# A change to a kernel

A Trainium2 kernel in Tile for eight cores. Each change is traced through the code before it is run; then its result is given, and at the end why.

## The inputs

From the reference program:

~~~python
D_MODEL = 1024
BATCH = 1
SEQ = 256
DEPTH = 2
CHUNK = 64
EPS = 1e-6
F_MIN = 1e-6
DKA = 128
HA = D_MODEL // DKA
WA = HA * DKA
HB = 8
DKB = D_MODEL // HB
DVB = 2 * DKB
WB_QK = HB * DKB
WB_V = HB * DVB
ROPE_BASE = 10000.0
RET_GN_EPS = 1e-5
NC = 64
HC = D_MODEL // NC
WC = HC * NC
W_LORA = 64
A_LORA = 64
RWKV_GN_EPS = 64e-5
C_SHIFT = 3 * WC + 2 * W_LORA + 2 * A_LORA
IN_SIZES = (WA, WA, WA, WA, WA,
            WB_QK, WB_QK, WB_V, WB_V,
            C_SHIFT, WC,
            3 * D_MODEL)
IN_OFFSETS = tuple(int(v) for v in np.cumsum(IN_SIZES)[:-1])
N_IN = int(sum(IN_SIZES))
kernel_name = "hybrid_hgrn2_retention_rwkv7_bidir"
_first_inputs = setup_float32
_narrow_inputs = setup_float32
~~~

The reference program's inputs, by name, type and shape, before any split over the cores:

~~~text
x: bfloat16 [1, 256, 1024]
norm_g: bfloat16 [2, 1024]
w_in: bfloat16 [2, 1024, 18688]
hgrn_lb_logits: bfloat16 [2, 2, 1024]
hgrn_norm_g: bfloat16 [2, 8, 128]
ret_norm_g: bfloat16 [2, 8, 256]
ret_norm_b: bfloat16 [2, 8, 256]
rwkv_mu: bfloat16 [2, 2, 3328]
rwkv_w0: bfloat16 [2, 2, 1024]
rwkv_w_lora_b: bfloat16 [2, 2, 64, 1024]
rwkv_a0: bfloat16 [2, 2, 1024]
rwkv_a_lora_b: bfloat16 [2, 2, 64, 1024]
rwkv_k_k: bfloat16 [2, 1024]
rwkv_k_a: bfloat16 [2, 1024]
rwkv_r_k: bfloat16 [2, 1024]
rwkv_ln_g: bfloat16 [2, 16, 64]
rwkv_ln_b: bfloat16 [2, 16, 64]
w_branch_a: bfloat16 [2, 1024, 1024]
w_branch_b: bfloat16 [2, 2048, 1024]
w_branch_c: bfloat16 [2, 1024, 1024]
w_out: bfloat16 [2, 1024, 1024]
final_norm_g: bfloat16 [1024]
~~~

## The kernel

This version passes the check below. Parts that the changes do not touch are left out, as marked.

~~~python
import numpy as np
from concourse import mybir
import concourse.bass as bass
A = mybir.AluOpType
F = mybir.ActivationFunctionType
BF = mybir.dt.bfloat16
F32 = mybir.dt.float32
U16 = mybir.dt.uint16
D = 1024
T = 256
OFF_A = 0
OFF_B = 5120
# ... lines 13 to 16 left out
GRP = [list(range(8))]
# ... lines 18 to 39 left out
    for li, hs in enumerate((16, 8)):
# ... lines 41 to 58 left out
def kernel(tc, ins, outs):
    nc = tc.nc
    V_, S_, G_, PE_ = nc.vector, nc.scalar, nc.gpsimd, nc.tensor
# ... lines 62 to 65 left out
    with es:
        cp = es.enter_context(tc.sbuf_pool(name="cp", bufs=1))
# ... lines 68 to 73 left out
        def sb(shape, dt=BF, tag=None, pool=None):
            uid[0] += 1
            return (pool or sp).tile(list(shape), dt, name=f"{tag}_{uid[0]}", tag=tag)
# ... lines 77 to 79 left out
        def ps(shape, dt=F32):
            return _ps(pc_, "pc", shape, dt)
        def psa(shape, dt=F32):
            return _ps(pa_, "pa", shape, dt)
        def psj(shape, dt=F32):
            return _ps(pj, "pj", shape, dt)
# ... lines 86 to 106 left out
        x_tok = sb([128, 2, 1024], BF, "T2")
# ... lines 108 to 112 left out
                        t=sb([128, 8, 384], BF, "wt", wp), b=sb([128, 8, 512], BF, "wb", wp),
# ... lines 114 to 156 left out
        W = [weight_tiles(), None]
        wl0 = weight_loads(0, W[0])
        def const(name, dt, shape, eng=None):
# ... lines 160 to 166 left out
        def vload(name, src, n, k=1):
# ... lines 168 to 173 left out
        ident = const("ident", BF, [128, 128])
# ... lines 175 to 195 left out
        bones = const("bones", BF, [128, 128])
# ... lines 197 to 202 left out
        for nm in ("rwkv_ln_g", "rwkv_ln_b", "hgrn_norm_g"):
# ... lines 204 to 207 left out
        vload("ngo", ins["norm_g"][:, own], 2)
# ... lines 209 to 215 left out
        dret = sb([128, 512], BF, "k_dret", cp)
        nc.sync.dma_start(out=dret[:], in_=dtab[ds(pid * 128, 128), :])
        next(wl0)
        fgb = sb([128, 128], BF, "fgb", cp)
        nc.gpsimd.dma_start(out=fgb[:], in_=ins["final_norm_g"][own].partition_broadcast(128))
        x_mine = sb([128, 2, 128], BF, "x_mine", cp)
        nc.sync.dma_start(out=x_mine[:], in_=xr[:, :, own])
        for _ in wl0:
            pass
        ones = sb([128, 128], BF, "ones", cp)
        V_.memset(ones[:], 1.0)
        onesf = sb([128, 256], F32, "onesf", cp)
        V_.memset(onesf[:], 1.0)
        epst = {}
        for i, e in enumerate((1e-6, 1e-5, 64e-5, 1e-12, 1.0)):
            t = sb([128, 1], F32, f"eps{i}", cp)
            V_.memset(t[:], e)
            epst[e] = t
        Pt = sb([128, 5, 258], BF, "Pt", cp)
        V_.memset(Pt[:], 0.0)
        pfc = sb([128, 2, 258], F32, "pfc", cp)
        V_.memset(pfc[:], 0.0)
        pfa = sb([128, 2, 258], F32, "pfa", cp)
        G_.memset(pfa[:], 0.0)
        NT0_ = sb([128, 2, 4, 64], BF, "NTZ", cp)
        G_.memset(NT0_[:], 0.0)
        SK = [sb([128, 2, 4, 64], BF, f"SK{k}", cp) for k in range(3)]
        for k in range(3):
            G_.memset(SK[k][:], 0.0)
        smk = sb([128, 6, 2, 32], BF, "smk", cp)
        G_.memset(smk[:], 0.0)
        N0 = sb([128, 2, 4, 64], BF, "NZ", cp)
# ... lines 248 to 256 stand in the diff
            t = sb(src.shape, F32, tag)
            act(t[:], src, F.Ln, bias=epst[eps][:], scale=scale)
            act(dst, t[:], F.Exp, scale=-0.5)
        wz = sb([128, 256], BF, "wz", cp)
        V_.memset(wz[:], 0.0)
        def warm(n, rhs):
            t = ps([128, 256])
            for _ in range(n):
                PE_.matmul(t[:], lhsT=wz[:, 0:128], rhs=rhs, start=True, stop=True)
        warm(15, wz[:])
        ss0 = sb([128, 2], F32, "ss0")
        scr = sb([128, 1024], BF, "T3")
        scr2 = sb([128, 1024], BF, "T1")
        act(scr[:], x_tok[:, 0, :], F.Square, accum_out=ss0[:, 0:1])
        V_.scalar_tensor_tensor(scr2[:], x_tok[:, 1, :], 1.0, x_tok[:, 1, :], A.mult, A.mult, accum_out=ss0[:, 1:2])
        rs0 = sb([128, 2], F32, "rs0")
        rsqrt(rs0[:], ss0[:], 1.0 / D, 1e-6)
        table("sigmoid_and_others")
        dgr = sb([128, 2, 128], BF, "dgr")
        for b in range(2):
            V_.tensor_scalar(dgr[:, b, :], ident[:], rs0[:, b:b + 1], None, A.mult)
        vec = sb([128, 20, 16], F32, "vec", cp)
        def vprep(s0, s1, n):
            vps = psa([128, s1 - s0, n], BF)
            for s in range(s0, s1):
                PE_.transpose(vps[:, s - s0, :], rows[0:n, s, :], ident[0:n, 0:n])
            V_.tensor_copy(vec[:, s0:s1, 0:n], vps[:])
        def vc(name, off=0):
            i = vidx[name]
            return vec[:, i, off:off + 1]
        vprep(0, 1, 16)
        hT = sb([128, 8, 256], BF, "hT")
        for kk in range(8):
            tp = ps([128, 256])
            for b in range(2):
                PE_.matmul(tp[:, b * 128:(b + 1) * 128], lhsT=x_tok[:, b, kk * 128:(kk + 1) * 128], rhs=dgr[:, b, :], start=True, stop=True)
            if kk % 2:
                V_.tensor_scalar(hT[:, kk, :], tp[:], vc("ng", kk), None, A.mult)
            else:
                S_.activation(hT[:, kk, :], tp[:], F.Copy, scale=vc("ng", kk))
        vprep(1, 6, 4)
        vprep(6, 8, 4)
        muc = sb([128, 5, 2], F32, "muc", cp)
        mv = vec[:, 1:6, 0:4].rearrange("p i (l d) -> p i l d", l=2)
        V_.tensor_add(muc[:].unsqueeze(3), mv[:, :, :, 0:1], mv[:, :, :, 1:2])
        V_.tensor_scalar(muc[:], muc[:], -1.0, 1.0, A.mult, A.add)
        na0 = sb([128, 4], F32, "na0", cp)
        V_.tensor_scalar(na0[:], vec[:, vidx["rwkv_a0"], 0:4], -1.0, None, A.mult)
        dg = [sb([128, 5, 3, 128], BF, f"dg{l}", cp) for l in range(2)]
        def make_dg(l, eng):
            for i in (3, 4, 1, 0, 2):
                eng.tensor_scalar(dg[l][:, i, 0, :], ident[:], muc[:, i, l:l + 1], None, A.mult)
                eng.tensor_scalar(dg[l][:, i, 1, :], ident[:], vc(f"mu{i}", 2 * l), None, A.mult)
                eng.tensor_scalar(dg[l][:, i, 2, :], ident[:], vc(f"mu{i}", 2 * l + 1), None, A.mult)
        make_dg(0, V_)
        make_dg(1, G_)
        HP = [slice(0, 64), slice(64, 128)]
        rest = {}
        def late_consts():
# ... lines 316 to 318 left out
            lbv = sb([128, 2, 2], F32, "lbv", cp)
            oml = sb([128, 2, 2], F32, "oml", cp)
            noml = sb([128, 2, 2], F32, "noml", cp)
            fml = sb([128, 2, 2], F32, "fml", cp)
            V_.memset(lbv[:], 0.0)
            lbd = sb([128, 2], F32, "lbd", cp)
            V_.tensor_sub(lbd[:], vec[:, lbl, 2:4], vec[:, lbl, 0:2])
            act(lbv[:, 1, :], lbd[:], F.Sigmoid)
            V_.tensor_scalar(oml[:], lbv[:], -1.0, 1.0, A.mult, A.add)
            V_.tensor_scalar(noml[:], lbv[:], 1.0, -1.0, A.mult, A.add)
            V_.tensor_scalar(fml[:], lbv[:], -1.0, 1e-6, A.mult, A.add)
            nka = sb([128, 2], F32, "nka", cp)
            V_.tensor_scalar(nka[:], vec[:, vidx["rwkv_k_a"], 0:2], -1.0, None, A.mult)
            idb = sb([128, 64], BF, "idb", cp)
            for h in range(2):
                V_.tensor_copy(idb[HP[h], :], ident[HP[h], HP[h]])
            swp = sb([128, 128], BF, "swp", cp)
            V_.tensor_copy(swp[:, 0:64], ident[:, 64:128])
            V_.tensor_copy(swp[:, 64:128], ident[:, 0:64])
            rest.update(lbv=lbv, oml=oml, noml=noml, fml=fml, nka=nka, swp=swp, idb=idb)
# ... lines 339 to 349 stand in the diff
            w = W[l]
# ... lines 351 to 359 stand in the diff
                    yield 131
            def shift(dst, i):
                PE_.matmul(dst, lhsT=dg[l][:, i, 0, :], rhs=Pt[:, i, 1:257], start=True, stop=False)
                PE_.matmul(dst, lhsT=dg[l][:, i, 1, :], rhs=Pt[:, i, 0:256], start=False, stop=False)
                PE_.matmul(dst, lhsT=dg[l][:, i, 2, :], rhs=Pt[:, i, 2:258], start=False, stop=True)
            def gate_part(k, sp_, i0):
                n = len(sp_)
                b = psj([128, n, 256])
                for j, (g, c0) in enumerate(sp_):
                    yield from projg(b[:, j, :], w[g], c0)
                gx = sb([128, n, 256], BF, f"gx{k % 2}")
# ... lines 371 to 374 left out
                gt = sb([128, n, 256], BF, f"gate{k}")
# ... lines 376 to 378 left out
                for j in range(n):
                    gate[i0 + j] = gt[:, j, :]
            def a_level(s, cv_, QK, X):
# ... lines 382 to 385 left out
                ref = cv[:, :, :, 0, s - 1:s].to_broadcast([128, 2, nb, s])
                G_.tensor_tensor(dv[:, :, :, 0, :], ref, cv[:, :, :, 0, :], A.subtract)
                G_.tensor_tensor(dv[:, :, :, 1, :], cv[:, :, :, 1, :], ref, A.subtract)
# ... lines 389 to 397 left out
                X[s] = xt
            def upto(g, n):
                for _ in range(n):
                    c_ = next(g, None)
                    if c_ is None:
                        return
                    yield c_
            def background():
                oml, noml, fml, lbv = (rest[k] for k in ("oml", "noml", "fml", "lbv"))
                b1 = psj([128, 2, 256])
                yield from projg(b1[:, 0, :], w["a"], 128)
                yield from projg(b1[:, 1, :], w["a"], 256)
# ... lines 410 to 415 left out
                V_.tensor_scalar(xa[:, 0:2, :], b1[:], -40.0, None, A.max)
                sig(slice(0, 2))
                b2 = psj([128, 256])
# ... lines 419 to 431 left out
                X = {}
# ... lines 433 to 514 left out
                mb = psj([128, 2, 256])
                for e in range(2):
                    PE_.matmul(mb[:, 0, :], lhsT=ones[:], rhs=obs[:, e, :], start=e == 0, stop=e == 1)
                    yield 131
                cb = sb([128, 2, 256], BF, "cenb")
                for e in range(2):
                    V_.scalar_tensor_tensor(cb[:, e, :], mb[:, 0, :], -1.0 / 256, obs[:, e, :], A.mult, A.add)
                sqb = sb([128, 2, 256], BF, "sqb")
                S_.activation(sqb[:], cb[:], F.Square)
                GB = sb([128, 2, 256], BF, "GB")
                HB = sb([128, 2, 256], BF, "HB")
                for e in range(2):
                    V_.tensor_scalar(GB[:, e, :], gate[1 + e], vc(f"ret_norm_g{e}", l), None, A.mult)
                    V_.tensor_scalar(HB[:, e, :], gate[1 + e], vc(f"ret_norm_b{e}", l), None, A.mult)
                V_.tensor_tensor(GB[:], cb[:], GB[:], A.mult)
                GA = sb([128, 256], BF, "GA")
                V_.tensor_scalar(GA[:], gate[0], vc("hgrn_norm_g", l), None, A.mult)
                ST = psa([128, 2, 256])
                x128 = X[128]
# ... lines 534 to 536 left out
                for s in (64, 32):
                    for n in range(128 // s):
                        o = 2 * s * n
                        b, po = o // 128, o % 128
                        lo, hi = slice(o, o + s), slice(o + s, o + 2 * s)
                        PE_.matmul(ST[po:po + s, b, hi], lhsT=X[s][:, 0, lo], rhs=X[s][:, 0, hi], start=True, stop=True, tile_position=(0, po))
                        PE_.matmul(ST[po + s:po + 2 * s, b, lo], lhsT=X[s][:, 1, hi], rhs=X[s][:, 1, lo], start=True, stop=True, tile_position=(0, po + s))
                    yield 220
                yield from upto(g2, 4)
                for g in range(8):
                    q, b = g % 4, g // 4
                    qs = slice(32 * q, 32 * q + 32)
                    PE_.matmul(ST[qs, b, 32 * g:32 * g + 32], lhsT=ident[qs, qs], rhs=dsum[qs, b, :], start=True, stop=True, tile_position=(32 * q, 32 * q))
                yield 220
                stb = sb([128, 2, 256], BF, "stb")
                S_.activation(stb[:], ST[:], F.Copy)
                yield from upto(g2, 4)
                for e in range(2):
                    PE_.matmul(mb[:, 1, :], lhsT=ones[:], rhs=sqb[:, e, :], start=e == 0, stop=e == 1)
                yield 262
                rsb = sb([128, 256], BF, "rsb")
                rsqrt(rsb[:], mb[:, 1, :], 1.0 / 256, 1e-5, "rsqb")
                yb = sb([128, 2, 256], BF, "yb")
                V_.tensor_tensor(yb[:], GB[:], rsb[:].unsqueeze(1).to_broadcast([128, 2, 256]), A.mult)
                ybo = sb([128, 2, 256], BF, "ybo")
                V_.tensor_tensor(ybo[:], yb[:], HB[:], A.add)
                R["send"]("b", ybo[:].rearrange("p a t -> p (a t)"))
                oa = psa([128, 256])
                for jb in range(2):
                    PE_.matmul(oa[:], lhsT=tok[:, jb, 0:128], rhs=stb[:, jb, :], start=jb == 0, stop=jb == 1)
                yield 262
                sqa = sb([128, 256], BF, "sqa")
                S_.activation(sqa[:], oa[:], F.Square)
                oag = sb([128, 256], BF, "oag")
                V_.tensor_tensor(oag[:], oa[:], GA[:], A.mult)
                yield from upto(g2, 6)
                msa = psa([128, 256])
# ... lines 574 to 585 stand in the diff
            def fg(on):
                if on:
                    hp[0] = tc.high_priority(offset=4000)
                    hp[0].__enter__()
                else:
                    hp[0].__exit__(None, None, None)
                    hp[0] = None
            def bg(ns):
                fg(False)
                debt[0] += ns
                while debt[0] > 0:
                    c_ = next(BG, None)
                    if c_ is None:
                        debt[0] = 0
                        break
                    debt[0] -= c_
                fg(True)
# ... lines 603 to 639 stand in the diff
                bm = sb([128, 2, 2], F32, "bm")
                for d in range(2):
                    V_.tensor_tensor_scan(pfc[:, d, 1:257], onesf[:], sw[:, d, :], 0.0, A.mult, A.add)
                V_.tensor_scalar(bm[:, 0, :], pfc[:, :, 128:129].rearrange("p d o -> p (d o)"), KAP, None, A.mult)
                V_.tensor_scalar(bm[:, 1, :], pfc[:, :, 128:129].rearrange("p d o -> p (d o)"), -KAP, None, A.mult)
                if l == 0:
                    late_consts()
                s10 = ps([128, 2, 256])
                shift(s10[:, 1, :], 1)
                LA = ps([128, 2, 256])
                for d in range(2):
# ... lines 651 to 653 left out
                kkr = sb([128, 256], BF, "kkr")
                V_.tensor_scalar(kkr[:], s10[:, 1, :], vc("rwkv_k_k", l), None, A.mult)
                sqk = sb([128, 256], BF, "sqk")
                S_.activation(sqk[:], s10[:, 1, :], F.Square, scale=vc("rwkv_k_k", l))
                kbf = sb([128, 256], BF, "kbf")
                S_.activation(kbf[:], s10[:, 1, :], F.Copy)
                table("natural_log_exp_and_others")
                proj(b1[:, 0, :], w["c"], 0)
                V_.tensor_copy(Pt[:, 0, 1:257], b1[:, 0, :])
                ssk = ps([128, 256])
                PE_.matmul(ssk[:], lhsT=bones[:], rhs=sqk[:], start=True, stop=True)
                inv = sb([128, 256], BF, "invk")
                rsqrt(inv[:], ssk[:], 1.0, 1e-12, "rsqk")
# ... lines 667 to 669 left out
                b2 = psj([128, 256])
                proj(b2[:], w["c"], 256)
                V_.tensor_copy(Pt[:, 2, 1:257], b2[:])
                shift(s10[:, 0, :], 0)
                rbf = sb([128, 256], BF, "rbf")
                S_.activation(rbf[:], s10[:, 0, :], F.Copy)
                BKD = sb([128, 2, 2, 256], BF, "BKD")
                an = sb([128, 2, 256], BF, "an")
                V_.tensor_scalar(an[:], ca[:], -1.0, None, A.add)
                tk = sb([128, 2, 256], BF, "tk")
                V_.tensor_scalar(tk[:], ca[:], rest["nka"][:, l:l + 1], 1.0, A.mult, A.add)
                kk_ = sb([128, 256], BF, "kk_")
                V_.tensor_tensor(kk_[:], kkr[:], inv[:], A.mult)
# ... lines 683 to 687 left out
                V_.tensor_tensor(BKD[:, :, 0, :], an[:], kk_[:].unsqueeze(1).to_broadcast([128, 2, 256]), A.mult)
                for d in range(2):
                    V_.tensor_tensor(XBK[:, d, 0], BKD[:, d, 0], EK[d], A.mult)
                    V_.tensor_tensor(XZR[:, d, 0, :], EZ[d], kk_[:], A.mult)
                bg(4200)
                nps = ps([128, 2, 4, 64])
                tps = ps([128, 2, 4, 64])
# ... lines 695 to 709 left out
                vfm = sb([128, 256], BF, "vfm")
# ... lines 711 to 722 left out
                for j in range(6):
# ... lines 724 to 726 left out
                    for d in range(2):
                        if j < 5:
                            if j != 4:
                                p1 = ps([128, 4, 64])
                            p2 = ps([128, 4, 2, 64])
                            for c in range(4):
                                for h in range(2):
                                    if j == 0:
                                        mmh(p2[HP[h], c, 0, :], N[HP[h], d, c, :], NT0_[HP[h], d, c, :], h)
                                    elif j == 4:
                                        mmh(p2[HP[h], c, 1, :], N[HP[h], d, c, :], NP[HP[h], d, c, 1, :], h)
                                    else:
                                        mmh(p2[HP[h], c], N[HP[h], d, c, :], NP[HP[h], d, c].rearrange("p a t -> p (a t)"), h)
                            for c in range(4):
                                for h in range(2):
                                    nt = NT0_[HP[h], d, c, :] if j == 0 else NP[HP[h], d, c, 0, :]
                                    mmh(p2[HP[h], c, 0, :] if j == 4 else p1[HP[h], c, :], nt, N[HP[h], d, c, :], h)
                            if j < 4:
                                S_.activation(NPn[:, d, :, 0, :], p2[:, :, 0, :], F.Copy)
                            if j == 4:
                                S_.activation(Nn[:, d], p2[:, :, 0, :], F.Copy)
                            elif d == 0:
                                V_.tensor_copy(Nn[:, d], p1[:])
                            else:
                                S_.activation(Nn[:, d], p1[:], F.Copy)
                            if j == 0:
                                V_.tensor_tensor(NPn[:, d, :, 1, :], NT0_[:, d], idb[:].unsqueeze(1).to_broadcast([128, 4, 64]), A.add)
                            else:
                                V_.tensor_tensor(NPn[:, d, :, 1, :], p2[:, :, 1, :], NP[:, d, :, 1, :], A.add)
                        else:
                            p2 = ps([128, 4, 64])
                            for c in range(4):
                                for h in range(2):
                                    mmh(p2[HP[h], c, :], N[HP[h], d, c, :], NP[HP[h], d, c, 1, :], h)
                            V_.tensor_tensor(NPn[:, d, :, 1, :], p2[:], NP[:, d, :, 1, :], A.add)
                        if d == 0:
                            if j in (1, 2, 3):
                                zr_scores(j - 1)
                                pass
                        else:
                            if j == 2:
                                vt = ps([128, 4, 64])
                                for c in range(4):
                                    for h in range(2):
                                        mmh(vt[HP[h], c, :], vfm[HP[h], ck(c)], cenm[HP[h], HP[h]], h)
                                vtk = sb([128, 4, 64], BF, "vtk")
                                S_.activation(vtk[:], vt[:], F.Copy)
                            if j == 4:
                                xt_ps = ps([128, 2, 2, 3, 64], BF)
                                for dd in range(2):
                                    for m in range(2):
                                        for s in range(3):
                                            c = s if dd == 0 else 3 - s
                                            for h in range(2):
                                                PE_.transpose(xt_ps[HP[h], dd, m, s, :], XBK[HP[h], dd, m, ck(c)], ident[HP[h], HP[h]], tile_position=(64 * h, 64 * h))
                                XT = sb([128, 2, 2, 3, 64], BF, "XT")
                                for dd in range(2):
                                    S_.activation(XT[:, dd], xt_ps[:, dd], F.Copy)
                            bg(1900)
                    N, NP = Nn, NPn
                    if j == 1:
                        ks = sb([128, 256], BF, "ksum")
# ... lines 789 to 795 stand in the diff
                def cc_(s, d):
# ... lines 797 to 803 stand in the diff
                    if sf_ > 0:
                        t.append((Ss[sf_ - 1], (0,), None, 0))
                    if sb_ > 0:
                        t.append((Ss[sb_ - 1], (1,), None, 1))
                    if c == 0:
                        t[3], t[-1] = t[-1], t[3]
                    if c == 3:
                        t[2], t[-1] = t[-1], t[2]
                    return t
                def o_mm(c, k0, k1):
                    ts = o_terms(c)
                    for k in range(k0, min(k1, len(ts))):
# ... lines 816 to 826 stand in the diff
                        for h in range(2):
                            mmh(B[HP[h], 0, d, :], KZ[HP[h], d, c, :], vtk[HP[h], c, :], h, True, s == 0)
                            if s > 0:
# ... lines 830 to 840 stand in the diff
                    V_.tensor_copy(U[:, s], B[:, 1])
                    if s < 3:
                        bg(450)
                        for d in range(2):
                            for h in range(2):
                                mmh(B[HP[h], 2, d, :], XT[HP[h], d, 1, s, :], vtk[HP[h], cc_(s, d), :], h, True, False)
                                mmh(B[HP[h], 2, d, :], XT[HP[h], d, 0, s, :], U[HP[h], s, d, :], h, False, True)
                        Ss[s] = sb([128, 2, 64], BF, f"Sb{s}")
                        if s == 0:
# ... lines 850 to 1012 stand in the diff
~~~

## The check

Each version is built for the chip and then run in the instruction-level simulator with its race detector on. The run must end, and the outputs must be finite and agree with the reference within bounds. A version can fail by a data race, a semaphore race, a deadlock, NaN or inf, wrong values, a read of memory that it has not written, or a refusal by the build. The simulator fills memory that was never written with NaN and refuses most reads of bytes that still belong to an earlier tile. Tile gives a tile its slot at its first write; tiles of one tag take their slots in the order in which the code first writes them, while other ready work may be reordered; a deadlock over slots is found when the kernel is built.

## Change 1, to the kernel above

~~~diff
--- before.py
+++ after.py
@@ -248,9 +248,9 @@
         G_.memset(N0[:], 0.0)
         Nb = [sb([128, 2, 4, 64], BF, f"Nb{z}", cp) for z in range(2)]
         NPb = [sb([128, 2, 4, 2, 64], BF, f"NPb{z}", cp) for z in range(2)]
-        msgf = sb([128, 132], F32, "msg", cp)
-        msg = msgf[:].bitcast(BF)
-        V_.memset(msgf[:], 0.0)
+        msgs = [sb([128, 66], F32, f"msg{i}", cp) for i in range(2)]
+        for i in range(2):
+            V_.memset(msgs[i][:], 0.0)
         iz = sb([128, 384], BF, "iz", cp)
         V_.memset(iz[:], 0.0)
         def rsqrt(dst, src, scale, eps, tag="rsq_t"):
@@ -339,11 +339,9 @@
         def late_vec():
             vprep(12, nslot[0], 2)
             G_.tensor_copy(iz[:, 128:256], ident[:])
-        def gather(dst, src, pat):
-            with tc.collective(replica_groups=GRP, shared_outs=[dst], sems=1) as cc:
-                (recv,) = cc.sems
-                cc.remote_dma_broadcast_einops(dst, src, remote_sem=recv, repeat=pat)
-                cc.wait_inc(recv, 16, acquire=[dst])
+        def pv(t, i):
+            v = t.rearrange("p (a b) -> p a b", a=4)
+            return v[:, 0:4:3, :] if i else v[:, 1:3, :]
         def mmh(o, lhsT, rhs, h, start=True, stop=True):
             PE_.matmul(o, lhsT=lhsT, rhs=rhs, start=start, stop=stop, tile_position=(64 * h, 64 * h))
         def layer(l, hT, finish, first=None):
@@ -351,9 +349,9 @@
             R = {}
             gate = [None] * 7
             R["gate"] = gate
-            def proj(dst, wt, c0, src=None):
+            def proj(dst, wt, c0):
                 for kk in range(8):
-                    PE_.matmul(dst, lhsT=wt[:, kk, c0:c0 + 128], rhs=(src or hT)[:, kk, 0:256], start=kk == 0, stop=kk == 7)
+                    PE_.matmul(dst, lhsT=wt[:, kk, c0:c0 + 128], rhs=hT[:, kk, :], start=kk == 0, stop=kk == 7)
             def projg(dst, wt, c0):
                 for kk in range(8):
                     PE_.matmul(dst, lhsT=wt[:, kk, c0:c0 + 128], rhs=hT[:, kk, :], start=kk == 0, stop=kk == 7)
@@ -574,12 +572,28 @@
                 PE_.matmul(msa[:], lhsT=ones[:], rhs=sqa[:], start=True, stop=True)
                 yield 131
                 rsa = sb([128, 256], BF, "rsa")
-                rsqrt(rsa[:], msa[:], 1.0 / 128, 1e-6, "rsqa")
+                rsqrt(rsa[:], msa[:], 1.0 / 128, 1e-6, "rsqk")
                 yao = sb([128, 256], BF, "yao")
                 V_.tensor_tensor(yao[:], oag[:], rsa[:], A.mult)
                 R["send"]("a", yao[:])
                 yield from g2
                 yield from g3
+                yg = R["yg"]
+                pb = psj([128, 256])
+                for r in range(16):
+                    PE_.matmul(pb[:], lhsT=w["br"][:, 8 + r, :], rhs=yg["b"][:, r // 2, (r % 2) * 256:(r % 2) * 256 + 256], start=r == 0, stop=r == 15)
+                    yield 131
+                mb_ = sb([128, 256], BF, "rbf")
+                V_.tensor_tensor(mb_[:], pb[:], gate[5], A.mult)
+                pa = psj([128, 256])
+                for r in range(8):
+                    PE_.matmul(pa[:], lhsT=w["br"][:, r, :], rhs=yg["a"][:, r, :], start=r == 0, stop=r == 7)
+                    yield 131
+                ma_ = sb([128, 256], BF, "kk_")
+                V_.tensor_tensor(ma_[:], pa[:], gate[4], A.mult)
+                m1 = sb([128, 256], BF, "invk")
+                V_.tensor_tensor(m1[:], ma_[:], mb_[:], A.add)
+                R["m1"] = m1
             BG = background()
             debt = [0]
             hp = [None]
@@ -603,37 +617,42 @@
             def ck(c):
                 return slice(64 * c, 64 * c + 64)
             def chain_c():
-                src = first["xg"] if first else hT
-                def evac(i, p, eng):
-                    if first:
-                        V_.tensor_tensor(Pt[:, i, 1:257], p, first["rsx"][:], A.mult)
-                    elif eng is S_:
-                        S_.activation(Pt[:, i, 1:257], p, F.Copy)
-                    else:
-                        V_.tensor_copy(Pt[:, i, 1:257], p)
                 b0 = psj([128, 2, 256])
-                proj(b0[:, 0, :], w["c"], 384, src)
+                b1 = psj([128, 2, 256])
+                s34 = ps([128, 2, 256])
                 if first:
-                    first["rs"]()
-                evac(3, b0[:, 0, :], S_)
-                proj(b0[:, 1, :], w["c"], 512, src)
-                evac(4, b0[:, 1, :], V_)
-                s34 = ps([128, 2, 256])
-                shift(s34[:, 0, :], 3)
+                    rsx = first["rsx"]
+                    for i in range(2):
+                        for k, (dst, c0) in enumerate(((b0[:, 0, :], 384), (b0[:, 1, :], 512), (b1[:, 1, :], 128))):
+                            if k == 2 - i:
+                                first["rs"](i)
+                            for kk in range(8):
+                                PE_.matmul(pv(dst, i), lhsT=w["c"][:, kk, c0:c0 + 128], rhs=first["xg"][:, i, kk, 0:128], start=kk == 0, stop=kk == 7)
+                            if i:
+                                V_.tensor_tensor(Pt[:, (3, 4, 1)[k], 1:257], dst, rsx[:], A.mult)
+                            if i and k == 1:
+                                shift(s34[:, 0, :], 3)
+                else:
+                    proj(b0[:, 0, :], w["c"], 384)
+                    S_.activation(Pt[:, 3, 1:257], b0[:, 0, :], F.Copy)
+                    proj(b0[:, 1, :], w["c"], 512)
+                    V_.tensor_copy(Pt[:, 4, 1:257], b0[:, 1, :])
+                    shift(s34[:, 0, :], 3)
                 th = sb([128, 256], BF, "th")
                 act(th[:], s34[:, 0, :], F.Tanh)
-                b1 = psj([128, 2, 256])
-                proj(b1[:, 1, :], w["c"], 128, src)
-                evac(1, b1[:, 1, :], V_)
                 if first:
                     first["hT"]()
+                else:
+                    proj(b1[:, 1, :], w["c"], 128)
+                    V_.tensor_copy(Pt[:, 1, 1:257], b1[:, 1, :])
+                R["open"]()
                 shift(s34[:, 1, :], 4)
                 ac = sb([128, 256], BF, "ac")
                 V_.tensor_copy(ac[:], s34[:, 1, :])
                 LW = ps([128, 2, 256])
                 for d in range(2):
                     PE_.matmul(LW[:, d, :], lhsT=wlb[:, l, d, :], rhs=th[:], start=True, stop=True)
-                sw = sb([128, 2, 256], F32, "sw")
+                sw = sb([128, 2, 256], F32, "dl1")
                 ca = sb([128, 2, 256], BF, "ca")
                 for d in range(2):
                     act(sw[:, d, :], LW[:, d, :], F.Sigmoid, bias=vc("rwkv_w0", 2 * l + d))
@@ -789,7 +808,7 @@
                         G_.tensor_tensor(ks[:], BKD[:, 0, 1, :], BKD[:, 1, 1, :], A.add)
                         rr = sb([128, 256], BF, "rr")
                         G_.tensor_scalar(rr[:], rbf[:], vc("rwkv_r_k", l), None, A.mult)
-                        qq = sb([128, 256], BF, "qq")
+                        qq = rr
                         G_.tensor_tensor(qq[:], rr[:], ks[:], A.mult)
                 PTf = NP
                 KZ, BR, KR = SK
@@ -797,7 +816,33 @@
                     return s if d == 0 else 3 - s
                 U = sb([128, 4, 2, 64], BF, "U")
                 Ss = [None] * 3
-                oc = [None, None]
+                oc = {}
+                bps = ps([128, 256])
+                PE_.matmul(bps[:], lhsT=bones[:], rhs=qq[:], start=True, stop=True)
+                bon = sb([128, 256], BF, "bon")
+                V_.tensor_tensor(bon[:], bps[:], vfm[:], A.mult)
+                GC = sb([128, 256], BF, "sqk")
+                V_.tensor_scalar(GC[:], gate[3], vc("rwkv_ln_g", l), None, A.mult)
+                HC = sb([128, 256], BF, "kkr")
+                V_.scalar_tensor_tensor(HC[:], bon[:], vc("rwkv_ln_b", l), gate[3], A.add, A.mult)
+                cgs = [sb([128, 2, 64], BF, f"cgc{i}") for i in range(2)]
+                sqs = [sb([128, 2, 64], BF, f"sqc{i}") for i in range(2)]
+                def gn_in(i):
+                    for j, src in enumerate((oc[1],) if i == 0 else (oc[0], oc[3])):
+                        sl = slice(0, 2) if i == 0 else slice(j, j + 1)
+                        v = src[:].rearrange("p (a b) -> p a b", b=64)
+                        S_.activation(sqs[i][:, sl], v, F.Square)
+                        V_.tensor_tensor(cgs[i][:, sl], v, pv(GC[:], i)[:, sl], A.mult)
+                def gn_out(i):
+                    vps = ps([128, 128])
+                    PE_.matmul(vps[:], lhsT=bones[:], rhs=sqs[i][:].rearrange("p a b -> p (a b)"), start=True, stop=True)
+                    rst = sb([128, 128], F32, f"rstc{i}")
+                    rsqrt(rst[:], vps[:], 1.0 / 64, 64e-5, f"rsqc{i}")
+                    y1 = sb([128, 2, 64], BF, f"yc1{i}")
+                    V_.tensor_tensor(y1[:], cgs[i][:], rst[:].rearrange("p (a b) -> p a b", b=64), A.mult)
+                    yc = sb([128, 2, 64], BF, f"yc{i}")
+                    V_.tensor_tensor(yc[:], y1[:], pv(HC[:], i), A.add)
+                    R["send"](f"c{i}", yc[:].rearrange("p a b -> p (a b)"))
                 def o_terms(c):
                     sf_, sb_ = c, 3 - c
                     t = [(vtk, (c,), KR[:, 0], None), (vtk, (c,), KR[:, 1], None), (U, (sf_, 0), BR[:, 0], None), (U, (sb_, 1), BR[:, 1], None)]
@@ -816,11 +861,8 @@
                         a_, ix, sc_, d = ts[k]
                         for h in range(2):
                             rhs = XZR[HP[h], d, 1, ck(c)] if sc_ is None else sc_[HP[h], c, :]
-                            mmh(oc[c // 2][HP[h], (c % 2) * 64:(c % 2) * 64 + 64], a_[(HP[h],) + ix + (slice(0, 64),)], rhs, h, k == 0, k == len(ts) - 1)
+                            mmh(oc[c][HP[h], (c == 2) * 64:(c == 2) * 64 + 64], a_[(HP[h],) + ix + (slice(0, 64),)], rhs, h, k == 0, k == len(ts) - 1)
                 for s in range(4):
-                    if s == 3:
-                        oc[0] = ps([128, 128])
-                        oc[1] = ps([128, 128])
                     B = ps([128, 3, 2, 64])
                     for d in range(2):
                         c = cc_(s, d)
@@ -830,11 +872,9 @@
                                 mmh(B[HP[h], 0, d, :], XZR[HP[h], d, 0, ck(c)], Ss[s - 1][HP[h], d, :], h, False, True)
                     wt_ = sb([128, 2, 64], BF, f"wt{s % 2}")
                     V_.tensor_copy(wt_[:], B[:, 0])
+                    bg(450)
                     if s == 3:
-                        o_mm(1, 0, 9)
-                        o_mm(2, 0, 9)
-                    else:
-                        bg(450)
+                        gn_out(0)
                     for d in range(2):
                         for h in range(2):
                             mmh(B[HP[h], 1, d, :], PTf[HP[h], d, cc_(s, d), 1, :], wt_[HP[h], d, :], h)
@@ -850,163 +890,152 @@
                             V_.tensor_copy(Ss[s][:], B[:, 2])
                         else:
                             V_.tensor_tensor(Ss[s][:], B[:, 2], Ss[s - 1][:], A.add)
-                        bg(450)
+                        if s == 2:
+                            oc[1] = oc[2] = ps([128, 128])
+                            o_mm(1, 0, 9)
+                            o_mm(2, 0, 9)
+                            gn_in(0)
+                        else:
+                            bg(450)
                     else:
-                        o_mm(0, 0, 4)
-                        o_mm(3, 0, 4)
-                        bps = ps([128, 256])
-                        PE_.matmul(bps[:], lhsT=bones[:], rhs=qq[:], start=True, stop=True)
-                        bon = sb([128, 256], BF, "bon")
-                        V_.tensor_tensor(bon[:], bps[:], vfm[:], A.mult)
-                        o_mm(0, 4, 9)
-                        o_mm(3, 4, 9)
-                GC = sb([128, 256], BF, "GC")
-                V_.tensor_scalar(GC[:], gate[3], vc("rwkv_ln_g", l), None, A.mult)
-                HC = sb([128, 256], BF, "HC")
-                V_.scalar_tensor_tensor(HC[:], bon[:], vc("rwkv_ln_b", l), gate[3], A.add, A.mult)
-                sq = sb([128, 256], BF, "sqc")
-                cg = sb([128, 256], BF, "cgc")
-                vps = ps([128, 256])
-                for i in range(2):
-                    hs = slice(128 * i, 128 * i + 128)
-                    S_.activation(sq[:, hs], oc[i][:], F.Square)
-                    V_.tensor_tensor(cg[:, hs], oc[i][:], GC[:, hs], A.mult)
-                bg(400)
-                for i in range(2):
-                    hs = slice(128 * i, 128 * i + 128)
-                    PE_.matmul(vps[:, hs], lhsT=bones[:], rhs=sq[:, hs], start=True, stop=True)
-                rst = sb([128, 256], F32, "rstc")
-                rsqrt(rst[:], vps[:], 1.0 / 64, 64e-5)
-                y1 = sb([128, 256], BF, "yc1")
-                V_.tensor_tensor(y1[:], cg[:], rst[:], A.mult)
-                yc = sb([128, 256], BF, "yc")
-                V_.tensor_tensor(yc[:], y1[:], HC[:], A.add)
-                return yc
-            yg = {"a": sb([128, 8, 256], BF, "T1"), "b": sb([128, 8, 512], BF, "ygb"), "c": sb([128, 8, 256], BF, "T2")}
-            with tc.collective(replica_groups=GRP, shared_outs=[yg[k][:] for k in "bac"], sems=3) as cc:
-                csem = dict(zip("bac", cc.sems))
+                        for c in (0, 3):
+                            oc[c] = ps([128, 64])
+                            o_mm(c, 0, 4)
+                        for c in (0, 3):
+                            o_mm(c, 4, 9)
+                gn_in(1)
+                gn_out(1)
+            blk = ExitStack()
+            def open_block():
+                yg = {"a": sb([128, 8, 256], BF, "T1"), "b": sb([128, 8, 512], BF, "ygb")}
+                for k, tg in (("c", "T2"), ("m", "T3"), ("x", "XG")):
+                    t = sb([128, 2, 8, 128], BF, tg) if k != "x" else sb([128, 2, 8, 66], F32, tg)
+                    R[k] = t
+                    for i in range(2):
+                        yg[f"{k}{i}"] = t[:, i]
+                names = ("b", "a", "c0", "c1", "m0", "m1", "x0", "x1")
+                cc = blk.enter_context(tc.collective(replica_groups=GRP, shared_outs=[yg[k][:] for k in names], sems=8))
+                csem = dict(zip(names, cc.sems))
                 def send(k, src):
                     cc.remote_dma_broadcast_einops(yg[k][:], src, remote_sem=csem[k], repeat="R p f -> S p R f")
                     cc.wait_inc(csem[k], 16, acquire=[yg[k][:]])
                 R["send"] = send
-                fg(True)
-                yc = chain_c()
-                send("c", yc[:])
-                fg(False)
-                for _ in BG:
-                    pass
+                R["yg"] = yg
+            R["open"] = open_block
+            fg(True)
+            chain_c()
+            fg(False)
+            for _ in BG:
+                pass
             if l == 0:
                 W[1] = weight_tiles()
                 rest["wl1"] = weight_loads(1, W[1])
-                for _ in range(7):
+                for _ in range(9):
                     next(rest["wl1"])
-            pa = [ps([128, 256]) for _ in range(3)]
-            for r in range(16):
-                PE_.matmul(pa[1][:], lhsT=w["br"][:, 8 + r, :], rhs=yg["b"][:, r // 2, (r % 2) * 256:(r % 2) * 256 + 256], start=r == 0, stop=r == 15)
-            mb_ = sb([128, 256], BF, "mxb")
-            V_.tensor_tensor(mb_[:], pa[1][:], gate[5], A.mult)
-            for r in range(8):
-                PE_.matmul(pa[0][:], lhsT=w["br"][:, r, :], rhs=yg["a"][:, r, :], start=r == 0, stop=r == 7)
-            ma_ = sb([128, 256], BF, "mxa")
-            V_.tensor_tensor(ma_[:], pa[0][:], gate[4], A.mult)
-            warm(7, ma_[:])
-            m1 = sb([128, 256], BF, "m1")
-            V_.tensor_tensor(m1[:], ma_[:], mb_[:], A.add)
-            for r in range(8):
-                PE_.matmul(pa[2][:], lhsT=w["br"][:, 24 + r, :], rhs=yg["c"][:, r, :], start=r == 0, stop=r == 7)
-            mc = sb([128, 256], BF, "mc")
-            V_.tensor_tensor(mc[:], pa[2][:], gate[6], A.mult)
-            mx = sb([128, 256], BF, "mx")
-            V_.tensor_tensor(mx[:], mc[:], m1[:], A.add)
-            warm(14, mx[:])
+            for i in range(2):
+                pcx = ps([128, 2, 64])
+                for r in range(8):
+                    PE_.matmul(pcx[:].rearrange("p a b -> p (a b)"), lhsT=w["br"][:, 24 + r, :], rhs=R["c"][:, i, r, :], start=r == 0, stop=r == 7)
+                mc = sb([128, 2, 64], BF, f"mc{i}")
+                V_.tensor_tensor(mc[:], pcx[:], pv(gate[6], i), A.mult)
+                mx = sb([128, 2, 64], BF, f"mx{i}")
+                V_.tensor_tensor(mx[:], mc[:], pv(R["m1"][:], i), A.add)
+                R["send"](f"m{i}", mx[:].rearrange("p a b -> p (a b)"))
             po_mm = finish(w)
-            mg = sb([128, 8, 256], BF, "T3")
-            gather(mg[:], mx[:], "R p f -> S p R f")
-            return po_mm(mg)
+            warm(10, wz[:])
+            po_mm(R["m"], R["send"])
+            blk.close()
+            return R["x"]
         PEONLY = {mybir.EngineType.PE}
+        xhi = sb([128, 2, 128], BF, "xhi", cp)
+        xlo = sb([128, 2, 128], BF, "xlo", cp)
         def finish0(w):
-            po = ps([128, 256])
-            PE_.matmul(po[:], lhsT=x_mine[:, 0, :], rhs=iz[:, 128:384], start=True, stop=False)
-            PE_.matmul(po[:], lhsT=x_mine[:, 1, :], rhs=iz[:, 0:256], start=False, stop=False)
-            def mm(mg):
-                for r in range(8):
-                    PE_.matmul(po[:], lhsT=w["o"][:, r, :], rhs=mg[:, r, :], start=False, stop=r == 7)
-                xs = sb([128, 256], BF, "xsq")
-                S_.activation(xs[:], po[:], F.Square)
-                V_.tensor_scalar(msg[:, 0:256], po[:], vc("ngo", 1), None, A.mult)
-                fs = ps([128, 2])
-                for b in range(2):
-                    PE_.matmul(fs[:, b:b + 1], lhsT=xs[:, b * 128:b * 128 + 128], rhs=ones[:, 0:1], start=True, stop=True)
-                V_.tensor_copy(msgf[:, 128:130], fs[:])
-                warm(21, msg[:, 0:256])
-                return po
+            po = [ps([128, 128]) for _ in range(2)]
+            izb = iz[:].rearrange("p (a b) -> p a b", b=64)
+            for i, (r0, r1) in enumerate(((izb[:, 3:5], izb[:, 1:3]), (izb[:, 2:6:2], izb[:, 1:4:2]))):
+                pw = po[i][:].rearrange("p (a b) -> p a b", b=64)
+                PE_.matmul(pw, lhsT=x_mine[:, 0, :], rhs=r0, start=True, stop=False)
+                PE_.matmul(pw, lhsT=x_mine[:, 1, :], rhs=r1, start=False, stop=False)
+            def mm(mg, send):
+                for i in range(2):
+                    for r in range(8):
+                        PE_.matmul(po[i][:], lhsT=w["o"][:, r, :], rhs=mg[:, i, r, :], start=False, stop=r == 7)
+                for i in range(2):
+                    xs = sb([128, 128], BF, f"xsq{i}")
+                    S_.activation(xs[:], po[i][:], F.Square)
+                    V_.tensor_scalar(msgs[i][:, 0:64].bitcast(BF), po[i][:], vc("ngo", 1), None, A.mult)
+                    fs = ps([128, 1])
+                    PE_.matmul(fs[:], lhsT=xs[:], rhs=ones[:, 0:1], start=True, stop=True)
+                    V_.tensor_copy(msgs[i][:, 64:65], fs[:])
+                    send(f"x{i}", msgs[i][:])
+                for i in range(2):
+                    S_.activation(xhi[:, i], po[i][:], F.Copy)
+                    V_.tensor_tensor(xlo[:, i], po[i][:], xhi[:, i], A.subtract)
+                warm(14, wz[:])
             return mm
         with tc.manual_schedule(engines=PEONLY):
-            po0 = layer(0, hT, finish0)
-        xgf = sb([128, 8, 132], F32, "T3")
-        gather(xgf[:], msgf[:], "R p f -> S p R f")
+            xgf = layer(0, hT, finish0)
         xg = xgf[:].bitcast(BF)
-        xhi = sb([128, 256], BF, "xhi", cp)
-        xlo = sb([128, 256], BF, "xlo", cp)
-        S_.activation(xhi[:], po0[:], F.Copy)
-        V_.tensor_tensor(xlo[:], po0[:], xhi[:], A.subtract)
-        fss = sb([128, 2], F32, "fss")
-        V_.tensor_reduce(fss[:], xgf[:, :, 128:130].rearrange("p r b -> p b r"), axis=mybir.AxisListType.X, op=A.add)
-        frs = sb([128, 2], F32, "frs")
-        rsqrt(frs[:], fss[:], 1.0 / D, 1e-6)
+        dgr1 = []
+        for i in range(2):
+            fss = sb([128, 1], F32, f"ffs{i}")
+            V_.tensor_reduce(fss[:], xgf[:, i, :, 64:65].rearrange("p r o -> p (r o)"), axis=mybir.AxisListType.X, op=A.add)
+            frs = sb([128, 1], F32, f"ffr{i}")
+            rsqrt(frs[:], fss[:], 1.0 / D, 1e-6, f"ffl{i}")
+            dgr1.append(sb([128, 128], BF, f"dgx{i}"))
+            V_.tensor_scalar(dgr1[i][:], ident[:], frs[:], None, A.mult)
         table("sigmoid_and_others")
-        dgr1 = sb([128, 2, 128], BF, "dgr")
-        for b in range(2):
-            V_.tensor_scalar(dgr1[:, b, :], ident[:], frs[:, b:b + 1], None, A.mult)
         rsx = sb([128, 256], BF, "rsx")
         hT1 = sb([128, 8, 256], BF, "hT")
-        def rs_mm():
-            rsp = ps([128, 256])
-            for b in range(2):
-                PE_.matmul(rsp[:, b * 128:b * 128 + 128], lhsT=ones[:], rhs=dgr1[:, b, :], start=True, stop=True)
-            V_.tensor_copy(rsx[:], rsp[:])
-        for k, sl in (("t", (slice(0, 1), slice(0, 1), slice(0, 256, 128))), ("b", (slice(0, 1), slice(0, 1), slice(0, 512, 128))),
+        def rs_mm(i):
+            rsp = ps([128, 2, 64])
+            PE_.matmul(rsp[:].rearrange("p a b -> p (a b)"), lhsT=ones[:], rhs=dgr1[i][:], start=True, stop=True)
+            V_.tensor_copy(pv(rsx[:], i), rsp[:])
+        for k, sl in (("b", (slice(0, 1), slice(0, 1), slice(0, 512, 128))),
                       ("m", (slice(0, 1), slice(0, 1), slice(0, 512, 128))), ("a", (slice(0, 1), slice(0, 1), slice(384, 385))),
                       ("o", (slice(0, 1), slice(0, 1), slice(0, 1)))):
             n = len(range(*sl[2].indices(512)))
-            G_.tensor_copy(W[1][k][sl], xg[0:1, 0:1, 0:n])
-        G_.tensor_copy(W[1]["br"][0:1, 0:32:8, 0:1], xg[0:1, 0:4, 0:1])
+            G_.tensor_copy(W[1][k][sl], xg[0:1, 1, 0:1, 0:n])
+        G_.tensor_copy(W[1]["br"][0:1, 0:32:8, 0:1], xg[0:1, 1, 0:4, 0:1])
         for _ in rest["wl1"]:
             pass
         def make_hT1():
-            for r in range(0, 8, 2):
-                V_.tensor_tensor(hT1[:, r:r + 2, :], xg[:, r:r + 2, 0:256], rsx[:].unsqueeze(1).to_broadcast([128, 2, 256]), A.mult)
-        fmsg = [sb([128, 66], F32, f"fmsg{b}", cp) for b in range(2)]
-        for b in range(2):
-            V_.memset(fmsg[b][:], 0.0)
-        fint = sb([128, 2, 8, 66], F32, "T1")
-        fin = [fint[:, b] for b in range(2)]
+            hv = hT1[:].rearrange("p k (a b) -> p k a b", a=4)
+            rv = rsx[:].rearrange("p (o a b) -> p o a b", o=1, a=4)
+            for r in range(0, 8, 4):
+                for i in range(2):
+                    sl = slice(0, 4, 3) if i else slice(1, 3)
+                    V_.tensor_tensor(hv[:, r:r + 4, sl, :], xg[:, i, r:r + 4, 0:128].rearrange("p k (a b) -> p k a b", b=64), rv[:, :, sl, :].to_broadcast([128, 4, 2, 64]), A.mult)
         def finish1(w):
             po = [ps([128, 128]) for _ in range(2)]
             for b in range(2):
-                bs = slice(128 * b, 128 * b + 128)
-                PE_.matmul(po[b][:], lhsT=xhi[:, bs], rhs=ident[:], start=True, stop=False)
-                PE_.matmul(po[b][:], lhsT=xlo[:, bs], rhs=ident[:], start=False, stop=False)
-            def mm(mg):
+                PE_.matmul(po[b][:], lhsT=xhi[:, b], rhs=ident[:], start=True, stop=False)
+                PE_.matmul(po[b][:], lhsT=xlo[:, b], rhs=ident[:], start=False, stop=False)
+            def mm(mg, send):
                 for b in range(2):
-                    bs = slice(128 * b, 128 * b + 128)
                     for r in range(8):
-                        PE_.matmul(po[b][:], lhsT=mg[:, r, bs], rhs=w["o"][:, r, :], start=False, stop=r == 7)
-                    xs = sb([128, 128], BF, f"fsq{b}")
-                    S_.activation(xs[:], po[b][:], F.Square, accum_out=fmsg[b][:, 64:65])
-                    V_.tensor_tensor(fmsg[b][:, 0:64].bitcast(BF), po[b][:], fgb[:], A.mult)
-                with tc.collective(replica_groups=GRP, shared_outs=fin, sems=2) as cc:
-                    for b in range(2):
-                        cc.remote_dma_broadcast_einops(fin[b], fmsg[b][:], remote_sem=cc.sems[b], repeat="R p f -> S p R f")
-                        cc.wait_inc(cc.sems[b], 16, acquire=[fin[b]])
+                        PE_.matmul(po[b][:], lhsT=mg[:, b, r, :], rhs=w["o"][:, r, :], start=False, stop=r == 7)
+                    xs = sb([128, 128], BF, f"xsq{b}")
+                    S_.activation(xs[:], po[b][:], F.Square, accum_out=msgs[b][:, 64:65])
+                    V_.tensor_tensor(msgs[b][:, 0:64].bitcast(BF), po[b][:], fgb[:], A.mult)
+                    send(f"x{b}", msgs[b][:])
             return mm
         with tc.manual_schedule(engines=PEONLY):
-            layer(1, hT1, finish1, dict(xg=xg, rs=rs_mm, rsx=rsx, hT=make_hT1))
+            fin = layer(1, hT1, finish1, dict(xg=xg, rs=rs_mm, rsx=rsx, hT=make_hT1))
         ot = sb([128, 2, 8, 128], BF, "T2")
+        frs = []
         for b in range(2):
             fss = sb([128, 1], F32, f"ffs{b}")
-            V_.tensor_reduce(fss[:], fin[b][:, :, 64:65].rearrange("p r o -> p (r o)"), axis=mybir.AxisListType.X, op=A.add)
-            frs = sb([128, 1], F32, f"ffr{b}")
-            rsqrt(frs[:], fss[:], 1.0 / D, 1e-6, f"ffl{b}")
-            V_.tensor_scalar(ot[:, b], fin[b][:, :, 0:64].bitcast(BF), frs[:], None, A.mult)
-            nc.sync.dma_start(out=out[0, b * 128:b * 128 + 128, :], in_=ot[:, b].rearrange("p r n -> p (r n)"))
+            if b:
+                S_.activation(sb([128, 8], F32, "ffj")[:], fin[:, b, :, 64:65].rearrange("p r o -> p (r o)"), F.Copy, accum_out=fss[:])
+            else:
+                V_.tensor_reduce(fss[:], fin[:, b, :, 64:65].rearrange("p r o -> p (r o)"), axis=mybir.AxisListType.X, op=A.add)
+            frs.append(sb([128, 1], F32, f"ffr{b}"))
+            rsqrt(frs[b][:], fss[:], 1.0 / D, 1e-6, f"ffl{b}")
+            V_.tensor_scalar(ot[:, b], fin[:, b, :, 0:64].bitcast(BF), frs[b][:], None, A.mult)
+            ob_ = ot[:, b].rearrange("p r n -> p (r n)")
+            if b == 0:
+                nc.sync.dma_start(out=out[0, 64:192, :], in_=ob_)
+            else:
+                nc.sync.dma_start(out=out[0, 0:64, :], in_=ob_[0:64])
+                nc.scalar.dma_start(out=out[0, 192:256, :], in_=ob_[64:128])
~~~

### Trace

1. The hunks, in order.
- Setup: `msgf`/`msg` become `msgs`, two tiles `[128, 66]` F32, zeroed.
- Helpers: `gather` goes. `pv(t, i)` arrives: blocks 1,2 of four 64-token blocks for i=0, blocks 0,3 for i=1.
- `proj` loses `src`.
- `background`: tag "rsqk" replaces "rsqa". The b and a branch products move in, with `pb`, `pa` in psj and tags rbf, kk_, invk.
- `chain_c` head: `b0`, `b1`, `s34` are declared first. Layer 1 projects in two token halves with `first["rs"](i)`. `R["open"]()` follows. `sw` takes tag dl1.
- `qq` aliases `rr`.
- Group norm is split into `gn_in`/`gn_out`, with tags sqk and kkr reused. The `oc` tiles are reshaped.
- `open_block`: tags T1, ygb, T2, T3, XG and eight semaphores. The branch c product and merge send run per half.
- `finish0`, the bridge to layer 1, `finish1` and the output are split by halves.

2. `msgs`: 64 F32 columns hold 128 BF values and column 64 holds the sum of squares. Column 65 is covered by the memset. `send(f"x{i}", msgs[i][:])` therefore reads only written bytes.

3. `pv`: `v[:, 0:4:3, :]` picks indices 0 and 3, so its shape is [128, 2, 64], and `1:3` gives the same shape. Matmul with a 3-D output and a flat `rhs` already occurs: `mmh(p2[HP[h], c], ..., NP[HP[h], d, c].rearrange("p a t -> p (a t)"), h)`. The element counts are both 128.

4. Do the two halves in one PSUM bank damage each other? `b0` is 2 x 256 fp32 = 2048 bytes, one bank. For i=0, k=0, eight matmuls write columns 64:192 of `b0[:, 0]`, with `start=kk == 0`. For i=0, k=1 the start clears the bank's bits but, by the Trainium skill's PSUM page, not its data. Each eight-matmul group finishes before the next group begins, so no open sum is cut. The sums are whole.

5. Is `rsx` complete when it is read? Its only printed writer is `rs_mm(i)`: `V_.tensor_copy(pv(rsx[:], i), rsp[:])`. That writes columns 64:192 for i=0, and columns 0:64 and 192:256 for i=1. The tile is allocated by `rsx = sb([128, 256], BF, "rsx")`, and no memset of it is printed. The calls sit behind `if k == 2 - i:`.
- i=0, k=0 and k=1: 2 - 0 = 2, so there is no call. `if i:` is false, so there is no evacuation.
- i=0, k=2: `first["rs"](0)` writes columns 64:192.
- i=1, k=0: 2 - 1 = 1, so there is no call. The eight matmuls run, then `if i:` is true and `V_.tensor_tensor(Pt[:, (3, 4, 1)[k], 1:257], dst, rsx[:], A.mult)` reads all 256 columns.
- i=1, k=1: only here does `first["rs"](1)` write columns 0:64 and 192:256.
So the evacuation of `Pt[:, 3]` stands in program order before the writer of half its second operand.

6. Could scheduling repair that order? Both the reading `V_.tensor_tensor` and the writing `V_.tensor_copy` are traced in code order. Dependencies follow the access history, so the later write to `rsx` becomes a write-after-read behind the evacuation. The writer cannot be moved in front of it, on any schedule.

7. Could those bytes hold something valid? `rsx` is created once, between the layers. Layer 0 has `first=None` and takes the `else` branch, so it never writes `rsx`. Columns 0:64 and 192:256 have no earlier writer under this name. The multiply takes 128 of its 256 columns from unwritten bytes. `shift(s34[:, 0, :], 3)` would then spread the result into `th` and the decay path.

8. `finish0` identity slices: ident occupies `iz` blocks 2 and 3. For i=0, `izb[:, 3:5]` and `izb[:, 1:3]` match the old column ranges 192:320 and 64:192. For i=1, `2:6:2` gives blocks 2 and 4, and block 4 is zero just as block 5 is. `1:4:2` gives blocks 1 and 3. These agree with the old result.

9. `XG` reuse: layer 1's `open_block` takes the slot after `first["hT"]()` and after the `xg` matmuls. All printed reads of layer 0's `xgf` precede it in code, so the slot can be released. In layer 0, `R["open"]()` comes before the first printed `bg(4200)`, so `R["send"]` exists before the background uses it.

10. psj slots: `b0` and `b1` are now live together, so two slots are needed. The pool sizes are among the lines left out. `mb` already spans `upto(g2, 4)`, but the definition of `g2` is also left out, so no slot fault is claimed.

11. `qq = rr` makes the multiply in place on GpSimd, with the same elements for input and output; each core handles its own partitions. `GC` and `HC` reuse sqk and kkr. The printed readers of those earlier tiles (`ssk`, `kk_`) come before, so this raises no fault.

12. Output rows: half 0 goes to rows 64:192 and half 1 to 0:64 and 192:256. This matches `pv`, and both DMAs come from HWDGE engines.

13. Weighing: the premature read of `rsx` at i=1, k=0 in layer 1 is certain on every schedule. The pool sizes remain unproved but give no definite fault. A finite but wrong result is unlikely, since never-written bytes are NaN in the simulator. The symptom may appear as NaN, yet the first event is a read of never-written memory. The forecast is a failure by that read.

Verdict before the run: it reads memory that it has not written, or goes out of bounds (chance of passing: 4 in 100).

### Result

The version read memory that it had not written, or went out of bounds.

~~~text
concourse.bass_interp.WorkerFailure: Worker process crashed during simulation: 1 (exit code 1), 2 (exit code 1), 3 (exit code 1), 4 (exit code 1), 5 (exit code 1), 6 (exit code 1), 7 (exit code 1), 8 (exit code 1)
Worker 1 raised RuntimeError: Attempt to read data for sbuf tensor rsx_290_1610 (id: 207) accessed memory that's partially uninitialized
(The other workers' errors are in this exception's `raised`, and on stderr.)
~~~

## Trying a fix

Step 5 found it: worker 1's partially uninitialized `rsx_290_1610` (id: 207) is `rsx`, lacking 128 of 256 columns when `Pt[:, 3]` is evacuated. `first["rs"](1)` must precede that read. Correcting `if k == 2 - i:` keeps both halves; a memset would only yield wrong zeros.

~~~diff
--- before.py
+++ after.py
@@ -625,5 +625,5 @@
                     for i in range(2):
                         for k, (dst, c0) in enumerate(((b0[:, 0, :], 384), (b0[:, 1, :], 512), (b1[:, 1, :], 128))):
-                            if k == 2 - i:
+                            if k == 2 - 2 * i:
                                 first["rs"](i)
                             for kk in range(8):
~~~

The calls now fall at i=0, k=2 and i=1, k=0, so all 256 columns precede the first evacuation. `dgr1[1]` is traced earlier and needs no later matmul. The order of first writes is still two `rsp` tiles, then `s34`, so no new PSUM slot demand arises. A later race, likely only in reused tags or remote buffers, may have been hidden by the stop in layer 1. Chance of passing: 85 in 100.

The patched version passed the check.

The run confirms the cure in the simulator, not on a chip: both halves of `rsx` are written before the first evacuation. In queue order `rs_mm(1)` now stands before the first eight i=1 matmuls. They read `w["c"]` and `first["xg"]` but not `rsx`, yet they now stand behind a matmul that waits for `dgr1[1]`. A call after the `kk` loop would also precede the read. The later race that the try allowed for, in reused tags or remote buffers, did not show.

## Why change 1 failed

The deciding rule, in the check's statement and the message, is that unwritten memory may as a rule not be read. Before the change `first["rs"]()` took no half: one call filled all 256 columns and stood before `evac(3, b0[:, 0, :], S_)`. By the code's own order a chip would be harmed too: half of `Pt[:, 3]` would be scaled by whatever bytes lay in `rsx`. Not run on a chip.

The trace in hindsight. The forecast was right. Steps 5, 6 and 7 decided it and hold: the order of the calls, the write-after-read that closes reordering, and the absence of an earlier writer.

Step 10 left the psj slots open because the pool sizes are left out. The result settles it: a deadlock over slots is found when the kernel is built, and the failing version got through the build and failed during simulation. The patched version keeps the same `b0` and `b1` allocations and passed. Step 12 speaks of both output DMAs, but the diff prints three: one for half 0 and two for half 1. All three are issued from sync or scalar, so its conclusion stands. Step 13 allowed for NaN as the symptom but forecast the read; the message shows that the read itself was refused.

To carry over. When a loop is split into halves and a helper fills a shared operand one half per call, run the call condition for every pair of indices and check that all halves are written before the first read of the whole operand.
